# A change to a kernel

A Trainium2 kernel in Tile. Each change is traced through the code before it is run; then its result is given, and at the end why.

## The inputs

From the reference program:

~~~python
D_MODEL = 1024
BATCH = 1
SEQ = 2048
DEPTH = 1
CHUNK = 64
D_MLSTM = D_MODEL // 2
D_POOL = D_MODEL - D_MLSTM
N_HEADS = 4
HEAD_DIM = D_MLSTM // N_HEADS
CONV_WIDTH = 4
POOL_WINDOWS = (2, 4, 8, 16)
N_POOL_GROUPS = len(POOL_WINDOWS)
POOL_GROUP_DIM = D_POOL // N_POOL_GROUPS
N_EXPERT_GROUPS = 4
EXPERTS_PER_GROUP = 8
N_EXPERTS = N_EXPERT_GROUPS * EXPERTS_PER_GROUP
TOP_K = 2
D_EXPERT = D_MODEL // 2
MOE_BLOCK = 128
EPS = 1e-6
COL_U = 0
COL_V = COL_U + D_MLSTM
COL_O = COL_V + D_MLSTM
COL_I = COL_O + D_MLSTM
COL_F = COL_I + N_HEADS
COL_P = COL_F + N_HEADS
IN_COLS = COL_P + D_POOL
kernel_name = "hybrid_mlstm_pool_hmoe_block"
_drawn_inputs = setup_inputs
def setup_inputs(seed: int = 0) -> dict:
    key = jax.random.key(seed)
    ks = jax.random.split(key, 28)
    L = DEPTH
    def nrm(k, shape, scale):
        return jax.random.normal(k, shape, jnp.float32) * scale
    return {
        'x': nrm(ks[0], (BATCH, SEQ, D_MODEL), 1.0),
        'c': nrm(ks[1], (BATCH, D_MODEL), 1.0),
        'ada_w': nrm(ks[2], (L, D_MODEL, 6 * D_MODEL), D_MODEL ** -0.5),
        'ada_b': nrm(ks[3], (L, 6 * D_MODEL), 0.02),
        'norm1_g': 1.0 + nrm(ks[4], (L, D_MODEL), 0.02),
        'w_in': nrm(ks[5], (L, D_MODEL, IN_COLS), D_MODEL ** -0.5),
        'conv_w': nrm(ks[6], (L, CONV_WIDTH, D_MLSTM), CONV_WIDTH ** -0.5),
        'conv_b': nrm(ks[7], (L, D_MLSTM), 0.02),
        'w_q': nrm(ks[8], (L, N_HEADS, HEAD_DIM, HEAD_DIM), HEAD_DIM ** -0.5),
        'w_k': nrm(ks[9], (L, N_HEADS, HEAD_DIM, HEAD_DIM), HEAD_DIM ** -0.5),
        'b_igate': nrm(ks[10], (L, N_HEADS), 0.1),
        'b_fgate': jnp.linspace(3.0, 6.0, N_HEADS, dtype=jnp.float32)[None, :] + nrm(ks[11], (L, N_HEADS), 0.1),
        'mlstm_norm_g': 1.0 + nrm(ks[12], (L, D_MLSTM), 0.02),
        'mlstm_skip': 1.0 + nrm(ks[13], (L, D_MLSTM), 0.1),
        'w_pool': nrm(ks[14], (L, N_POOL_GROUPS, POOL_GROUP_DIM, POOL_GROUP_DIM), POOL_GROUP_DIM ** -0.5),
        'b_pool': nrm(ks[15], (L, D_POOL), 0.02),
        'pool_scale': 1.0 + nrm(ks[16], (L, D_POOL), 0.1),
        'w_out': nrm(ks[17], (L, D_MODEL, D_MODEL), D_MODEL ** -0.5),
        'norm2_g': 1.0 + nrm(ks[18], (L, D_MODEL), 0.02),
        'w_router_group': nrm(ks[19], (L, D_MODEL, N_EXPERT_GROUPS), D_MODEL ** -0.5),
        'b_router_group': nrm(ks[20], (L, N_EXPERT_GROUPS), 0.01),
        'w_router_expert': nrm(ks[21], (L, D_MODEL, N_EXPERTS), D_MODEL ** -0.5),
        'b_router_expert': nrm(ks[22], (L, N_EXPERTS), 0.01),
        'w_expert_gate': nrm(ks[23], (L, N_EXPERTS, D_MODEL, D_EXPERT), D_MODEL ** -0.5),
        'w_expert_up': nrm(ks[24], (L, N_EXPERTS, D_MODEL, D_EXPERT), D_MODEL ** -0.5),
        'w_expert_down': nrm(ks[25], (L, N_EXPERTS, D_EXPERT, D_MODEL), D_EXPERT ** -0.5),
        'final_g': 1.0 + nrm(ks[26], (D_MODEL,), 0.02),
    }
def setup_inputs(seed=0):
    import zlib
    import numpy as np
    out = dict(_drawn_inputs(seed))
    spreads = {}
    factors = {'b_igate': 200.0,
     'mlstm_norm_g': 3.791,
     'b_pool': 3.513,
     'b_router_group': 14.089,
     'b_router_expert': 15.047,
     'final_g': 21.64,
     'norm2_g': 2.682}
    for name, (base, spread) in spreads.items():
        noise = np.random.default_rng([zlib.crc32(name.encode()), seed]).standard_normal(out[name].shape)
        drawn = base * np.exp(spread * noise) if base else spread * noise
        out[name] = jnp.asarray(drawn.astype(out[name].dtype))
    for name, factor in factors.items():
        out[name] = (out[name] * factor).astype(out[name].dtype)
    return out
~~~

## The kernel

This version passes the check below. Parts that the changes do not touch are left out, as marked.

~~~python
from contextlib import ExitStack
import concourse.bass as bass
import concourse.tile as tile
from concourse import mybir
from concourse.bass import ds
from concourse._compat import with_exitstack
F32 = mybir.dt.float32
F32R = mybir.dt.float32r
BF16 = mybir.dt.bfloat16
I32 = mybir.dt.int32
AF = mybir.ActivationFunctionType
OP = mybir.AluOpType
AX = mybir.AxisListType
PSUM = bass.MemoryType.PSUM
DRAM = bass.MemoryType.DRAM
P = 128
T = 2048
D = 1024
DM = 512
NH = 4
DH = 128
EPS = 1e-6
NE = 32
NGR = 4
EPG = 8
DE = 512
KT = D // P
CH = 512
NT = CH // P
NC = T // CH
CAP = T
BIG = 3.0e38
COL_U, COL_V, COL_O, COL_I, COL_P = 0, 512, 1024, 1536, 1544
WINDOWS = (2, 4, 8, 16)
HALO = 15
NB = 3
def bc(ap, shape):
    return ap.to_broadcast(shape)
def row_ap(ap, n, parts=P):
    return bass.AP(tensor=ap.tensor, offset=ap.offset, ap=[[0, parts], [1, n]])
@with_exitstack
def body(ctx, tc, x, c, ada_w, ada_b, norm1_g, w_in, conv_w, conv_b, w_q, w_k, b_igate, b_fgate,
# ... lines 43 to 45 left out
    V, S, G, PE, SP = nc.vector, nc.scalar, nc.gpsimd, nc.tensor, nc.sync
    x2 = x.rearrange("b s d -> (b s) d")
    o2 = out.rearrange("b s d -> (b s) d")
    dram = ctx.enter_context(tc.tile_pool(name="dram", bufs=1, space=DRAM))
    acc = dram.tile([T, D], F32, name="acc")
    h2d = dram.tile([T, D], F32, name="h2d")
    table = dram.tile([NE * CAP, 2], F32, name="table")
    const = ctx.enter_context(tc.tile_pool(name="const", bufs=1))
    ident = const.tile([P, P], F32, name="ident")
    V.memset(ident, 1.0)
    G.affine_select(ident, ident, pattern=[[-1, P]], compare_op=OP.is_equal, fill=0.0, base=0, channel_multiplier=1)
    gfd = dram.tile([1, D], F32, name="gfd")
    mad = dram.tile([NC, 2, NH, 2, NT // 2, P], F32, name="mad")
    base_e = const.tile([P, NE], F32, name="base_e")
    G.iota(base_e, pattern=[[CAP, NE]], base=0, channel_multiplier=0, allow_small_or_imprecise_dtypes=True)
    carry = const.tile([P, NE], F32, name="carry")
    V.tensor_copy(carry, base_e)
    cnt_i = const.tile([P, NE], I32, name="cnt_i")
    def rsqrt(pool, v, shape, name):
        y = pool.tile(shape, F32, name=name)
        t = pool.tile(shape, F32, name=name + "_t")
        V.tensor_scalar(y.bitcast(I32), v.bitcast(I32), -0.5, 1597463007.0, op0=OP.mult, op1=OP.add)
        for _ in range(3):
            V.scalar_tensor_tensor(t, v, -0.5, y, op0=OP.mult, op1=OP.mult)
            V.tensor_tensor(t, t, y, op=OP.mult)
            V.scalar_tensor_tensor(y, t, 1.5, y, op0=OP.add, op1=OP.mult)
        return y
    def split(hi, lo, src, lo_eng=None):
        S.activation(hi, src, AF.Copy)
        (lo_eng or V).tensor_tensor(lo, src, hi.bitcast(F32), op=OP.subtract)
    with ExitStack() as actx:
        ca = actx.enter_context(tc.tile_pool(name="ca", bufs=1))
        wk = actx.enter_context(tc.tile_pool(name="wk", bufs=2))
        small = actx.enter_context(tc.tile_pool(name="small", bufs=2))
        ps = actx.enter_context(tc.tile_pool(name="ps", bufs=4, space=PSUM))
        def big(shape):
            return ps.tile(shape, F32, name="big", tag="big", bufs=4)
        def sm(shape):
            return ps.tile(shape, F32, name="sm", tag="sm", bufs=4)
        cc = ca.tile([P, KT], F32, name="cc")
        SP.dma_start(cc, c.rearrange("b (p j) -> p (b j)", p=P))
        n1 = ca.tile([P, KT], F32, name="n1")
        SP.dma_start(n1, norm1_g[0].rearrange("(p j) -> p j", p=P))
        ab = ca.tile([P, 2, KT], F32, name="ab")
        SP.dma_start(ab, bass.AP(tensor=ada_b.tensor, offset=ada_b.offset, ap=[[KT, P], [D, 2], [1, KT]]))
        silc = ca.tile([P, KT], F32, name="silc")
        S.activation(silc, cc, AF.Silu)
        ones = ca.tile([P, P], F32, name="ones")
        V.memset(ones, 1.0)
        A1 = ca.tile([P, KT], F32, name="A1")
        B1 = ca.tile([P, KT], F32, name="B1")
        A2 = ca.tile([P, D], F32, name="A2")
        B2 = ca.tile([P, D], F32, name="B2")
        gate_a = ca.tile([P, D], F32, name="gate_a")
        aw = ada_w[0].rearrange("(p j) n -> p j n", j=KT)
        def ada_sum(six, a):
            for j in range(KT):
                w = wk.tile([P, D], F32, name="adaw", tag="h2", bufs=2)
                SP.dma_start(w, aw[:, j, six * D:(six + 1) * D])
                s = silc[:, j:j + 1]
                if j == 0:
                    V.tensor_scalar(a, w, s, None, op0=OP.mult)
                else:
                    V.scalar_tensor_tensor(a, w, s, a, op0=OP.mult, op1=OP.add)
                yield
        def ada_col(six, dst, bias, g):
            a = wk.tile([P, D], F32, name="adaacc", tag="h2T", bufs=1)
            yield from ada_sum(six, a)
            pc = sm([P, KT])
            for j in range(KT):
                PE.matmul(pc[:, j:j + 1], a[:, j::KT], ones[:, 0:1], start=True, stop=True)
            V.tensor_tensor(dst, pc, bias, op=OP.add)
            if g is not None:
                V.scalar_tensor_tensor(dst, dst, 1.0, g, op0=OP.add, op1=OP.mult)
            yield
        def ada_row(six, dst, g):
            yield from ada_sum(six, dst)
            for hf in range(2):
                s = slice(hf * 512, hf * 512 + 512)
                b = wk.tile([P, 512], F32, name="adab", tag="xrh", bufs=2)
                SP.dma_start(b, row_ap(ada_b[0, six * D + hf * 512:six * D + hf * 512 + 512], 512))
                pr = sm([P, 512])
                PE.matmul(pr, ones, dst[:, s], start=True, stop=True)
                V.tensor_tensor(dst[:, s], pr, b, op=OP.add)
                if g is not None:
                    gr = wk.tile([P, 512], F32, name="adag", tag="x1h", bufs=3)
                    SP.dma_start(gr, row_ap(g[hf * 512:hf * 512 + 512], 512))
                    V.scalar_tensor_tensor(dst[:, s], dst[:, s], 1.0, gr, op0=OP.add, op1=OP.mult)
                yield
        def ada_rest():
            yield from ada_row(2, gate_a, None)
            yield from ada_row(4, A2, norm2_g[0])
            yield from ada_row(3, B2, None)
            gate_f = wk.tile([P, D], F32, name="gate_f", tag="h2T", bufs=1)
            yield from ada_row(5, gate_f, None)
            SP.dma_start(gfd, gate_f[0:1, :])
            yield
        xqs = {}
        def load_x(ch):
            if ch >= NC:
                return
            for t in range(NT):
                xq = wk.tile([P, D], F32, name="xq", bufs=NT)
                r = (ch * NT + t) * P
                SP.dma_start(xq, x2[r:r + P, :])
                xqs[ch, t] = xq
        load_x(0)
        for _ in ada_col(1, A1, ab[:, 1, :], n1):
            pass
        for _ in ada_col(0, B1, ab[:, 0, :], None):
            pass
        wq_s = ca.tile([P, NH, DH], F32, name="wq_s")
        wk_s = ca.tile([P, NH, DH], F32, name="wk_s")
        wp_s = ca.tile([P, NH, DH], F32, name="wp_s")
# ... lines 160 to 163 left out
        vrow = wk.tile([36, P], F32, name="vrow", tag="t2k", bufs=3)
# ... lines 165 to 169 left out
        vec = ca.tile([P, 9, 4], F32, name="vec")
        V.tensor_copy(vec.rearrange("p a b -> p (a b)"), vps)
        cw, cb, ng, sk, bp, pscl = vec[:, 0:4, :], vec[:, 4, :], vec[:, 5, :], vec[:, 6, :], vec[:, 7, :], vec[:, 8, :]
        bps = ca.tile([P, 4], F32, name="bps")
        V.tensor_tensor(bps, bp, pscl, op=OP.mult)
        bi = ca.tile([NH, 1], F32, name="bi")
        bf = ca.tile([NH, 1], F32, name="bf")
        S.dma_start(bi, b_igate.rearrange("l h -> h l"))
        S.dma_start(bf, b_fgate.rearrange("l h -> h l"))
        wif = ca.tile([P, KT, 8], F32, name="wif")
        wi = w_in[0].rearrange("(p j) n -> p j n", j=KT)
        S.dma_start(wif, wi[:, :, COL_I:COL_I + 8])
        wr = ca.tile([P, KT, 36], F32, name="wr")
        S.dma_start(wr[:, :, 0:4], w_rg[0].rearrange("(p j) n -> p j n", j=KT))
        S.dma_start(wr[:, :, 4:36], w_re[0].rearrange("(p j) n -> p j n", j=KT))
        br = ca.tile([P, 36], F32, name="br")
        S.dma_start(br[:, 0:4], row_ap(b_rg, 4))
        S.dma_start(br[:, 4:36], row_ap(b_re, 32))
        pen = ca.tile([P, P], F32, name="pen")
        V.memset(pen, 0.0)
        G.affine_select(pen, pen, pattern=[[1, P]], compare_op=OP.is_ge, fill=1.0e30, base=0, channel_multiplier=-1)
        upper = ca.tile([P, P], BF16, name="upper")
        V.memset(upper, 1.0)
        G.affine_select(upper, upper, pattern=[[1, P]], compare_op=OP.is_gt, fill=0.0, base=0, channel_multiplier=-1)
        onesb = ca.tile([P, P], BF16, name="onesb")
        V.memset(onesb, 1.0)
        one4 = ca.tile([NH, P], F32, name="one4")
        V.memset(one4, 1.0)
        i4m = ca.tile([P, NGR], F32, name="i4m")
        G.iota(i4m, pattern=[[1, NGR]], base=0, channel_multiplier=0, allow_small_or_imprecise_dtypes=True)
        i8m = ca.tile([P, EPG], F32, name="i8m")
        G.iota(i8m, pattern=[[1, EPG]], base=0, channel_multiplier=0, allow_small_or_imprecise_dtypes=True)
        iott = ca.tile([P, T // P], F32, name="iott")
        G.iota(iott, pattern=[[P, T // P]], base=0, channel_multiplier=1, allow_small_or_imprecise_dtypes=True)
        wcor = ca.tile([P, NGR, HALO + 1], F32, name="wcor")
# ... lines 205 to 208 left out
        fill = wk.tile([P, P, 2], F32, name="fill", tag="t2k", bufs=3)
# ... lines 210 to 214 left out
        u = ca.tile([P, NH, 3 + CH], F32, name="u")
        V.memset(u[:, :, 0:3], 0.0)
        uc = ca.tile([P, NH, CH], F32, name="uc")
        pt = ca.tile([P, NH, HALO + CH], F32, name="pt")
        V.memset(pt[:, :, 0:HALO], 0.0)
        so = u[:, :, 3:3 + CH]
        utail = ca.tile([P, NH, 3], F32, name="utail")
        ptail = ca.tile([P, NH, HALO], F32, name="ptail")
        v1 = ca.tile([P, NT, NH, DH + 1], F32, name="v1")
        V.memset(v1[:, :, :, DH:DH + 1], 1.0)
        C = ca.tile([P, NH, DH + 1], F32, name="C")
        V.memset(C, 0.0)
        mx = ca.tile([NH, 1 + CH // 2], F32, name="mx")
        V.memset(mx[:, 0:1], 0.0)
        hh = ca.tile([P, KT, CH], F32R, name="hh")
        hl = ca.tile([P, KT, CH], F32R, name="hl")
        HK = KT // 2
        def mm3(out_, ah, al, bh, bl, first, last):
            PE.matmul(out_, ah, bh, start=first, stop=False)
            PE.matmul(out_, ah, bl, start=False, stop=False)
            PE.matmul(out_, al, bh, start=False, stop=last)
        def unit_list(ch):
            for vh in range(2):
                for kh in range(2):
                    yield "v", vh, kh
            for kind in "upo":
                for g in range(2):
                    for kh in range(2):
                        yield kind, g, kh
            for hf in range(2):
                for kk in (2, 3, 0, 1):
                    yield "w", hf, kk
        cols_of = {"u": COL_U, "p": COL_P, "o": COL_O, "v": COL_V}
        raw_q, unit_q = [], []
        def fetch(spec):
            kind, g, kh = spec
            ks = slice(kh * HK, (kh + 1) * HK)
            if kind == "w":
                raw = wk.tile([P, 2, 512], F32, name="wraw", tag="wraw", bufs=2)
                SP.dma_start(raw, w_out[0, kh * 2 * P:(kh + 1) * 2 * P, g * 512:g * 512 + 512]
                             .rearrange("(i p) n -> p i n", p=P))
            else:
                w = 264 if (kind, g) == ("v", 0) else 256
                raw = wk.tile([P, HK, w], F32, name="wraw", tag="wraw", bufs=2)
                c0 = cols_of[kind] + g * 256
# ... lines 260 to 263 left out
        def prepare():
            raw = raw_q.pop(0)
            hi = wk.tile(list(raw.shape), F32R, name="whi", tag="whi", bufs=2)
            lo = wk.tile(list(raw.shape), F32R, name="wlo", tag="wlo", bufs=2)
            split(hi, lo, raw)
            unit_q.append((hi, lo))
        specs = [s_ for ch in range(NC) for s_ in unit_list(ch)]
        pos = [0, 0]
        def next_unit():
            while pos[0] < len(specs) and pos[0] < pos[1] + 3:
                fetch(specs[pos[0]])
                pos[0] += 1
            while raw_q and len(unit_q) < 2:
                prepare()
                if pos[0] < len(specs):
                    fetch(specs[pos[0]])
                    pos[0] += 1
            pos[1] += 1
            return unit_q.pop(0)
        STEP = 6
        class Counter:
            n = 0
        def tick(n=3):
            Counter.n += n
            if Counter.n >= STEP:
                Counter.n = 0
                return True
            return False
        def in_v(ch, vh, ifc):
            w = 264 if vh == 0 else 256
            pb = [big([P, w]) for _ in range(NT)]
            for kh in range(2):
                hi, lo = next_unit()
                for t in range(NT):
                    for k in range(HK):
                        kk = kh * HK + k
                        mm3(pb[t], hh[:, kk, t * P:(t + 1) * P], hl[:, kk, t * P:(t + 1) * P],
                            hi[:, k, :], lo[:, k, :], kk == 0, kk == KT - 1)
                        if tick(1.5):
                            yield
# ... lines 304 to 307 left out
        def in_w(evac):
            pb = [big([P, CH]) for _ in range(2)]
            for kh in range(2):
                hi, lo = next_unit()
                for b in range(2):
                    for k in range(HK):
                        kk = kh * HK + k
                        mm3(pb[b], hi[:, k, b * P:(b + 1) * P], lo[:, k, b * P:(b + 1) * P],
                            hh[:, kk, :], hl[:, kk, :], kk == 0, kk == KT - 1)
                        if tick():
# ... lines 318 to 320 left out
        def ev_u(b, p_):
            S.activation(u[:, b, 3:3 + CH], p_, AF.Copy)
        def ev_p(b, p_):
            S.activation(pt[:, b, HALO:HALO + CH], p_, AF.Copy)
        def ev_o(b, p_):
            S.activation(so[:, b, :], p_, AF.Tanh, scale=0.5)
            V.tensor_scalar(so[:, b, :], so[:, b, :], 0.5, 0.5, op0=OP.mult, op1=OP.add)
        def out_w(ch, hf, ss, need_y):
            cs = slice(hf * 512, hf * 512 + 512)
            pb = [big([P, 512]) for _ in range(NT)]
            xr = {}
            for n, kk in enumerate((2, 3, 0, 1)):
                if n == 2:
                    need_y()
                hi, lo = next_unit()
                for i in range(2):
                    k = kk * 2 + i
                    src = so[:, k, :] if k < 4 else pt[:, k - 4, HALO:HALO + CH]
                    yh = wk.tile([P, CH], F32R, name="yh", bufs=2)
                    yl = wk.tile([P, CH], F32R, name="yl", bufs=2)
                    split(yh, yl, src)
                    for t in range(NT):
                        mm3(pb[t], yh[:, t * P:(t + 1) * P], yl[:, t * P:(t + 1) * P], hi[:, i, :], lo[:, i, :],
                            n == 0 and i == 0, n == 3 and i == 1)
                        if tick():
                            yield
            for t in range(NT):
                r = (ch * NT + t) * P
                xr = wk.tile([P, 512], F32, name="xrh", bufs=2)
                SP.dma_start(xr, x2[r:r + P, cs])
                x1 = wk.tile([P, 512], F32, name="x1h", bufs=3)
                V.tensor_tensor(x1, pb[t], gate_a[:, cs], op=OP.mult)
                G.tensor_tensor(x1, x1, xr, op=OP.add)
                SP.dma_start(acc[r:r + P, cs], x1)
                junk = wk.tile([P, 512], BF16, name="junk2", bufs=1)
                S.activation(junk, x1, AF.Square, accum_out=ss[:, t, hf:hf + 1])
        def make_hT(ch):
            ss = small.tile([P, NT], F32, name="ss1")
            xs = [xqs[ch, t] for t in range(NT)]
            for t in range(NT):
                junk = wk.tile([P, D], BF16, name="junk", tag="t2k", bufs=3)
# ... lines 362 to 367 left out
            for j in range(KT):
# ... lines 369 to 371 left out
                hf = wk.tile([P, CH], F32, name="hf", tag="t2k", bufs=3)
                S.activation(hf, p_, AF.Identity, scale=A1[:, j:j + 1], bias=B1[:, j:j + 1])
                V.tensor_copy(hh[:, j, :], hf)
                V.tensor_tensor(hl[:, j, :], hf, hh[:, j, :].bitcast(F32), op=OP.subtract)
                yield
        RT = 2
        RW = RT * P
        def rows(ch, ifc, res):
            for t0 in range(0, NT, RT):
# ... lines 381 to 384 left out
                ir = small.tile([NH, RW], F32, name="ir", bufs=1)
                fr = small.tile([NH, RW], F32, name="fr", tag="fr", bufs=1)
                lf = small.tile([NH, RW], F32, name="lf", bufs=1)
                br_ = small.tile([NH, RT, P], F32, name="brow", bufs=1)
                ma = small.tile([NH, 2, RT, P], F32, name="ma", bufs=1)
# ... lines 390 to 408 left out
                ws = small.tile([NH, RT, P], F32, name="wsr", tag="fr", bufs=1)
# ... lines 410 to 421 left out
                cols = small.tile([P, RT, 3, NH], F32, name="cols", bufs=4)
# ... lines 423 to 425 left out
        def conv():
            for h in range(NH):
                V.tensor_scalar(uc[:, h, :], u[:, h, 0:CH], cw[:, 0, h:h + 1], None, op0=OP.mult)
                for j in range(1, 4):
                    V.scalar_tensor_tensor(uc[:, h, :], u[:, h, j:j + CH], cw[:, j, h:h + 1], uc[:, h, :],
                                           op0=OP.mult, op1=OP.add)
                yield
            V.tensor_copy(utail, u[:, :, CH:CH + 3])
            V.tensor_copy(u[:, :, 0:3], utail)
            for h in range(NH):
                S.activation(uc[:, h, :], uc[:, h, :], AF.Silu, bias=cb[:, h:h + 1])
            yield
        def mlstm(ch, res):
            late = None
            for t in range(NT):
                cols = res[t // RT][:, t % RT]
                tk = slice(t * P, (t + 1) * P)
                den = small.tile([P, NH], F32, name="den")
                ssq = small.tile([P, NH], F32, name="ssq")
                bcs = wk.tile([P, NH, 2, P], F32, name="bcs", bufs=2)
# ... lines 446 to 449 left out
                for hp in range(2):
# ... lines 451 to 455 left out
                    qk = wk.tile([P, 4, P], F32, name="qk", bufs=2)
                    S.activation(qk, pqk, AF.Copy)
                    qks.append(qk)
                    Dm = wk.tile([P, 2, P], F32, name="Dm", bufs=2)
# ... lines 460 to 469 left out
                for hp in range(2):
# ... lines 471 to 476 left out
                    qs = wk.tile([P, 2, P], F32, name="qs", bufs=2)
                    V.tensor_tensor(qs, qk[:, 0:2, :], bcs[:, 2 * hp:2 * hp + 2, 1, :], op=OP.mult)
                    V.tensor_tensor(Dm, Dm, psk[:, 0:2, :], op=OP.mult)
                    kw = wk.tile([P, 2, P], F32, name="kw", bufs=2)
# ... lines 481 to 485 left out
                for hp in range(2):
# ... lines 487 to 497 left out
                    nu = wk.tile([P, 2, DH + 1], F32, name="nu", bufs=2)
                    S.activation(nu, pn, AF.Copy)
                    nus.append(nu)
                    for i in range(2):
                        h = 2 * hp + i
                        jk = wk.tile([P, DH], BF16, name="jk", bufs=1)
# ... lines 504 to 509 left out
        def mlstm_end(t, cols, nus, den, ssq):
            tk = slice(t * P, (t + 1) * P)
            V.tensor_tensor(den, den, cols[:, 2, :], op=OP.max)
            V.reciprocal(den, den)
# ... lines 514 to 518 left out
            hn = wk.tile([P, NH, P], F32, name="hn", bufs=1)
# ... lines 520 to 525 left out
            zt = wk.tile([P, NH, P], F32, name="zt", tag="t2k", bufs=3)
# ... lines 527 to 531 left out
        def y_mul():
            for h in range(NH):
                (G if h % 2 else V).tensor_tensor(so[:, h, :], so[:, h, :], uc[:, h, :], op=OP.mult)
            yield
        def pool(ch):
            V.tensor_copy(ptail, pt[:, :, CH:CH + HALO])
            n = HALO + CH
            for g, w in enumerate(WINDOWS):
                s = wk.tile([P, HALO + CH], F32, name="pl0", tag="t2k2", bufs=2)
                V.tensor_tensor(s[:, 1:n], pt[:, g, 1:n], pt[:, g, 0:n - 1], op=OP.add)
                lo, step = 1, 2
                while step < w:
                    s2 = wk.tile([P, HALO + CH], F32, name="pl1", tag="t2k2", bufs=2)
                    V.tensor_tensor(s2[:, lo + step:n], s[:, lo + step:n], s[:, lo:n - step], op=OP.add)
                    lo, step, s = lo + step, step * 2, s2
                if ch == 0:
                    V.tensor_tensor(s[:, HALO:2 * HALO + 1], s[:, HALO:2 * HALO + 1], wcor[:, g, :], op=OP.mult)
                V.scalar_tensor_tensor(s[:, HALO:n], s[:, HALO:n], 1.0 / w, pt[:, g, HALO:n], op0=OP.mult,
                                       op1=OP.subtract)
                py = sm([P, CH])
                PE.matmul(py, wp_s[:, g, :], s[:, HALO:n], start=True, stop=True)
                S.activation(pt[:, g, HALO:n], py, AF.Identity, scale=pscl[:, g:g + 1], bias=bps[:, g:g + 1])
                yield
        def second(ch, ss2):
            ss = small.tile([P, NT], F32, name="ss2s")
# ... lines 557 to 560 left out
            lg = small.tile([P, NT, 36], F32, name="lg")
            for t in range(NT):
                r = (ch * NT + t) * P
                h2 = wk.tile([P, D], F32, name="h2", tag="h2", bufs=2)
# ... lines 565 to 568 left out
                h2T = wk.tile([P, KT, P], F32, name="h2T", bufs=1)
# ... lines 570 to 582 left out
        def first_max(vals, n, iota, name):
            m = small.tile([P, NT, 1], F32, name=name + "m", bufs=1)
            V.tensor_reduce(m, vals, axis=AX.X, op=OP.max)
            k = small.tile([P, NT, n], F32, name=name + "k", bufs=1)
            V.tensor_tensor(k, vals, bc(m, [P, NT, n]), op=OP.is_equal)
            V.scalar_tensor_tensor(k, k, -16.0, bc(iota[:, None, :], [P, NT, n]), op0=OP.mult, op1=OP.add)
            kmin = small.tile([P, NT, 1], F32, name=name + "n", bufs=1)
            V.tensor_reduce(kmin, k, axis=AX.X, op=OP.min)
            V.tensor_tensor(k, k, bc(kmin, [P, NT, n]), op=OP.is_equal)
            return k, m
        scats = []
        def route(ch, lg):
            ge = lg[:, :, 0:NGR]
            og, gm = first_max(ge, NGR, i4m, "g")
            eg = small.tile([P, NT, NGR], F32, name="eg", bufs=1)
            V.tensor_tensor(eg, ge, bc(gm, [P, NT, NGR]), op=OP.subtract)
            S.activation(eg, eg, AF.Exp)
            gg = small.tile([P, NT, 1], F32, name="gg", bufs=1)
# ... lines 601 to 604 left out
            se = small.tile([P, NT, NGR, EPG], F32, name="se", bufs=1)
            es = small.tile([P, NT, EPG], F32, name="es", bufs=1)
# ... lines 607 to 613 left out
            e2 = small.tile([P, NT, EPG], F32, name="e2", bufs=1)
# ... lines 615 to 617 left out
            pay = small.tile([P, NT, 2, 2], F32, name="pay")
            dl = small.tile([P, NT, 1], F32, name="dl", bufs=1)
            V.tensor_tensor(dl, m2, m1, op=OP.subtract)
            S.activation(dl, dl, AF.Exp)
            dn = small.tile([P, NT, 1], F32, name="dn", bufs=1)
# ... lines 623 to 630 left out
            oh = small.tile([P, 2, NT, NGR, EPG], F32, name="oh", bufs=1)
# ... lines 632 to 636 left out
            ob = small.tile([P, NT, NE], BF16, name="ob", bufs=1)
# ... lines 638 to 640 left out
            for t in range(NT + 1):
                for t2 in range(min(t + 1, NT)):
                    PE.matmul(pr[:, t, :], upper if t2 == t else onesb, ob[:, t2, :], start=(t2 == 0),
                              stop=(t2 == min(t, NT - 1)))
            rk = small.tile([P, NT, NE], F32, name="rk", bufs=1)
            V.tensor_tensor(rk, pr[:, 0:NT, :], bc(carry[:, None, :], [P, NT, NE]), op=OP.add)
            V.tensor_tensor(carry, pr[:, NT, :], carry, op=OP.add)
            sl = small.tile([P, 2, NT], F32, name="sl", bufs=1)
# ... lines 649 to 651 left out
            si = small.tile([P, 2, NT], I32, name="si")
# ... lines 653 to 663 left out
        def step():
            while side:
                try:
                    next(side[0])
                    return
                except StopIteration:
                    side.pop(0)
        def finish(*gens):
            while any(g in side for g in gens):
                step()
        def dense(gen, every=1):
            n = 0
            for _ in gen:
                n += 1
                if n % every == 0:
                    step()
        for _ in make_hT(0):
            pass
        ss2 = None
        for ch in range(NC):
            load_x(ch + 1)
            if ch == 0:
                side.append(ada_rest())
            else:
                side.append(second(ch - 1, ss2))
            ifc = small.tile([P, NT, 8], F32, name="ifc")
# ... lines 690 to 712 left out
            ss2 = small.tile([P, NT, 2], F32, name="ss2")
            def need_y():
                finish(ml)
                if not done:
                    for _ in y_mul():
                        pass
                    done.append(1)
            done = []
            nxt = None
            for hf in range(2):
                dense(out_w(ch, hf, ss2, need_y))
                if hf == 0 and ch + 1 < NC:
                    nxt = make_hT(ch + 1)
                    side.insert(0, nxt)
            finish(*side)
        side.append(second(NC - 1, ss2))
        finish(*side)
        V.tensor_tensor(carry, carry, base_e, op=OP.subtract)
        V.tensor_copy(cnt_i, carry)
    lst = const.tile([1, 2 * NE + 1], I32, name="llist")
    def late_blocks(lp):
        nb = lp.tile([1, NE], F32, name="lnb")
        inc = lp.tile([1, NE], F32, name="linc")
        one = lp.tile([1, NE], F32, name="lone")
        jj = lp.tile([1, NE], F32, name="ljj")
        le = lp.tile([1, NE, NE], F32, name="lle")
        ej = lp.tile([1, NE], F32, name="lej")
        bj = lp.tile([1, NE], F32, name="lbj")
        V.memset(nb, 0.0)
        V.memset(one, 1.0)
        for b in range(NB, CAP // P):
            V.scalar_tensor_tensor(nb, carry[0:1, :], float(b * P), nb, op0=OP.is_gt, op1=OP.add)
        V.tensor_tensor_scan(inc, one, nb, 0.0, op0=OP.mult, op1=OP.add)
        V.tensor_scalar(jj, base_e[0:1, :], 1.0 / CAP, None, op0=OP.mult)
        V.tensor_tensor(le, bc(inc[:, None, :], [1, NE, NE]), bc(jj[:, :, None], [1, NE, NE]), op=OP.is_le)
        V.tensor_reduce(ej, le, axis=AX.X, op=OP.add)
        V.tensor_scalar(ej, ej, float(NE - 1), None, op0=OP.min)
        V.tensor_tensor(le, le, bc(nb[:, None, :], [1, NE, NE]), op=OP.mult)
        V.tensor_reduce(bj, le, axis=AX.X, op=OP.add)
        V.tensor_tensor(bj, jj, bj, op=OP.subtract)
        V.tensor_scalar(bj, bj, float(NB), float(CAP // P - 1), op0=OP.add, op1=OP.min)
        V.tensor_copy(lst[:, 0:NE], ej)
        V.tensor_copy(lst[:, NE:2 * NE], bj)
        V.tensor_copy(lst[:, 2 * NE:2 * NE + 1], inc[:, NE - 1:NE])
    with ExitStack() as mctx:
        cm = mctx.enter_context(tc.tile_pool(name="cm", bufs=1))
        wb = mctx.enter_context(tc.tile_pool(name="wb", bufs=2))
        ps = mctx.enter_context(tc.tile_pool(name="psm", bufs=2, space=PSUM))
        cnt = [nc.values_load(cnt_i[0:1, e:e + 1], min_val=0, max_val=CAP) for e in range(NE)]
        tab = table.rearrange("(e b p) k -> b e (p k)", b=CAP // P, p=P)
        tb = cm.tile([NB * NE, 2 * P], F32, name="tb")
        for b in range(NB):
            SP.dma_start(tb[b * NE:(b + 1) * NE, :], tab[b])
        tp = ps.tile([P, 2, NB * NE], F32, name="pxt", tag="pxt", bufs=2)
        for i in range(2):
            PE.transpose(tp[:, i, :], tb[:, i::2], ident[:NB * NE, :NB * NE])
        gts = cm.tile([P, NB * NE], F32, name="gts")
        V.tensor_copy(gts, tp[:, 1, :])
        gix = cm.tile([P, NB * NE], I32, name="gix")
        six = cm.tile([P, NB * NE], I32, name="six")
        V.tensor_copy(six, tp[:, 0, :])
        lim = cm.tile([P, NB, NE], F32, name="lim")
        for b in range(NB):
            V.tensor_scalar(lim[:, b, :], carry, float(b * P) if b else -1.0, float(T + 1), op0=OP.is_le, op1=OP.mult)
        tkf = cm.tile([P, NB * NE], F32, name="tkf")
        V.scalar_tensor_tensor(tkf, lim.rearrange("p b e -> p (b e)"), float(T - 1), tp[:, 0, :], op0=OP.add,
                               op1=OP.min)
        V.tensor_copy(gix, tkf)
        gate_f = cm.tile([P, D], F32, name="gate_f")
        SP.dma_start(gate_f, bass.AP(tensor=gfd.tensor, offset=gfd.offset, ap=[[0, P], [1, D]]))
        late_blocks(cm)
        egw = w_eg[0].rearrange("e (p j) n -> e p j n", j=KT)
        euw = w_eu[0].rearrange("e (p j) n -> e p j n", j=KT)
        edw = w_ed[0].rearrange("e (s p) n -> e p s n", p=P)
        raws, units, xgs = {}, {}, {}
        order = [g * EPG + i for i in range(EPG) for g in range(NGR)]
        def load(e):
            if e >= NE:
                return
            for m, src in enumerate((egw[order[e]], euw[order[e]], edw[order[e]])):
                n = 4 if m < 2 else 2
                for h in range(2):
                    raw = wb.tile([P, n, 2048 // n], F32, name="eraw", tag="eraw", bufs=6)
                    SP.dma_start(raw, src[:, h * n:(h + 1) * n, :])
                    raws[e, m, h] = raw
        def split_w(e, m, qs=range(4)):
            if e >= NE:
                return
            n, w = (2, 512) if m < 2 else (1, 1024)
            for q in qs:
                hi = wb.tile([P, n, w], F32R, name="ehi", tag=f"ehi{m}{q}", bufs=1)
                lo = wb.tile([P, n, w], F32R, name="elo", tag=f"elo{m}{q}", bufs=1)
                split(hi, lo, raws[e, m, q // 2][:, (q % 2) * n:(q % 2 + 1) * n, :], G if q == 3 else V)
                units[e, m, q] = hi, lo
        def gather(e):
            if e >= NE:
                return
            for b in range(NB):
                q = b * NE + order[e]
                xg = wb.tile([P, D], F32, name="xg", tag="xg" if b == 0 else "xgl", bufs=2 if b == 0 else 2)
                G.indirect_dma_start(out=xg, out_offset=None, in_=h2d[:, :], bounds_check=T - 1, oob_is_err=False,
                                     in_offset=bass.IndirectOffsetOnAxis(ap=gix[:, q:q + 1], axis=0))
                xgs[e, b] = xg
        def x_t(e, b):
            xg = xgs[e, b]
            xh = wb.tile([P, KT, P], F32R, name="xh", bufs=2)
            xl = wb.tile([P, KT, P], F32R, name="xl", bufs=2)
            for q in range(2):
                p_ = ps.tile([P, 4, P], F32, name="pxt", tag="pxt", bufs=2)
                for j in range(4):
                    PE.transpose(p_[:, j, :], xg[:, q * 4 + j::KT], ident)
                s = slice(q * 4, q * 4 + 4)
                S.activation(xh[:, s, :], p_, AF.Copy)
                V.tensor_tensor(xl[:, s, :], p_, xh[:, s, :].bitcast(F32), op=OP.subtract)
            return xh, xl
        def mm3(out_, ah, al, bh, bl, first, last):
            PE.matmul(out_, ah, bh, start=first, stop=False)
            PE.matmul(out_, ah, bl, start=False, stop=False)
            PE.matmul(out_, al, bh, start=False, stop=last)
        def core(e, b, x, after=None):
            xh, xl = x
            q = b * NE + order[e]
            after = after or (lambda m: None)
            pg = ps.tile([P, DE], F32, name="pg", bufs=1)
            for k in range(KT):
                hi, lo = units[e, 0, k // 2]
                mm3(pg, xh[:, k, :], xl[:, k, :], hi[:, k % 2, :], lo[:, k % 2, :], k == 0, k == KT - 1)
            a = wb.tile([P, DE], F32, name="act", bufs=1)
            S.activation(a, pg, AF.Silu)
            after(0)
            ah = wb.tile([P, 4, P], F32R, name="ah", bufs=1)
            al = wb.tile([P, 4, P], F32R, name="al", bufs=1)
            for h in range(2):
                cs = slice(h * 256, h * 256 + 256)
                pu = ps.tile([P, 256], F32, name="pu", bufs=2)
                for k in range(KT):
                    hi, lo = units[e, 1, k // 2]
                    mm3(pu, xh[:, k, :], xl[:, k, :], hi[:, k % 2, cs], lo[:, k % 2, cs], k == 0, k == KT - 1)
                V.tensor_tensor(a[:, cs], a[:, cs], pu, op=OP.mult)
            after(1)
            py = [ps.tile([P, 512], F32, name=f"py{hf}", bufs=1) for hf in range(2)]
            for h in range(2):
                p_ = ps.tile([P, 2, P], F32, name="pat", bufs=1)
                for j in range(2):
                    PE.transpose(p_[:, j, :], a[:, (2 * h + j) * P:(2 * h + j + 1) * P], ident)
                s = slice(2 * h, 2 * h + 2)
                S.activation(ah[:, s, :], p_, AF.Copy)
                V.tensor_tensor(al[:, s, :], p_, ah[:, s, :].bitcast(F32), op=OP.subtract)
                after(2 + h)
                for k in (2 * h, 2 * h + 1):
                    hi, lo = units[e, 2, k]
                    for hf in range(2):
                        cs = slice(hf * 512, hf * 512 + 512)
                        mm3(py[hf], ah[:, k, :], al[:, k, :], hi[:, 0, cs], lo[:, 0, cs], k == 0, k == 3)
            y = wb.tile([P, D], F32, name="y", bufs=2)
            for hf in range(2):
                cs = slice(hf * 512, hf * 512 + 512)
                V.scalar_tensor_tensor(y[:, cs], py[hf], gts[:, q:q + 1], gate_f[:, cs], op0=OP.mult, op1=OP.mult)
            after(4)
            G.indirect_dma_start(out=acc[:, :], out_offset=bass.IndirectOffsetOnAxis(ap=six[:, q:q + 1], axis=0),
                                 in_=y, in_offset=None, bounds_check=T - 1, oob_is_err=False, compute_op=OP.add)
        load(0)
        for m in range(3):
            split_w(0, m)
        gather(0)
        x0 = x_t(0, 0)
        load(1)
        for e in range(NE):
            gather(e + 1)
            for b in range(NB - 1, 0, -1):
                with tc.If(cnt[order[e]] > b * P):
                    core(e, b, x_t(e, b))
            nxt = []
            def after(m, e=e, nxt=nxt):
                if m == 0:
                    split_w(e + 1, 0)
                elif m == 1:
                    if e + 1 < NE:
                        nxt.append(x_t(e + 1, 0))
                elif m in (2, 3):
                    split_w(e + 1, 1, (0, 1) if m == 2 else (2, 3))
                else:
                    split_w(e + 1, 2)
                    load(e + 2)
            core(e, 0, x0, after)
            x0 = nxt[0] if nxt else None
    n_late = nc.values_load(lst[0:1, 2 * NE:2 * NE + 1], min_val=0, max_val=NE)
    with tc.If(n_late > 0):
        with ExitStack() as lctx:
            lb = lctx.enter_context(tc.tile_pool(name="lb", bufs=1))
            lw = lctx.enter_context(tc.tile_pool(name="lw", bufs=2))
            ps = lctx.enter_context(tc.tile_pool(name="psl", bufs=1, space=PSUM))
            gate_l = lb.tile([P, D], F32, name="gate_l")
            SP.dma_start(gate_l, bass.AP(tensor=gfd.tensor, offset=gfd.offset, ap=[[0, P], [1, D]]))
            wgr = w_eg[0].rearrange("e (p j) n -> e p (j n)", j=KT)
            wur = w_eu[0].rearrange("e (p j) n -> e p (j n)", j=KT)
            wdr = w_ed[0].rearrange("e (p j) n -> e p (j n)", j=4)
            tbl = table.rearrange("(e b p) k -> (e b) p k", b=CAP // P, p=P)
            with tc.For_i(0, n_late, 1) as j:
                ev = nc.values_load(lst[0:1, ds(j, 1)], engines=(mybir.EngineType.SP,), min_val=0, max_val=NE - 1)
                bv = nc.values_load(lst[0:1, ds(j + NE, 1)], engines=(mybir.EngineType.SP,), min_val=0,
                                    max_val=CAP // P - 1)
                sl = lb.tile([P, 2], F32, name="lsl")
                SP.dma_start(sl, tbl[ds(ev * (CAP // P) + bv, 1)].rearrange("a p k -> (a p) k"))
                gi = lb.tile([P, 1], I32, name="lgi")
                si = lb.tile([P, 1], I32, name="lsi")
                tf = lb.tile([P, 1], F32, name="ltf")
                V.tensor_copy(si, sl[:, 0:1])
                V.tensor_scalar(tf, sl[:, 0:1], float(T - 1), None, op0=OP.min)
                V.tensor_copy(gi, tf)
                xg = lb.tile([P, D], F32, name="lxg")
                G.indirect_dma_start(out=xg, out_offset=None, in_=h2d[:, :],
                                     in_offset=bass.IndirectOffsetOnAxis(ap=gi[:, 0:1], axis=0))
                xh = lb.tile([P, KT, P], F32R, name="lxh")
                xl = lb.tile([P, KT, P], F32R, name="lxl")
                for q in range(2):
                    p_ = ps.tile([P, 4, P], F32, name="lpx")
                    for i in range(4):
                        PE.transpose(p_[:, i, :], xg[:, q * 4 + i::KT], ident)
                    s = slice(q * 4, q * 4 + 4)
                    S.activation(xh[:, s, :], p_, AF.Copy)
                    V.tensor_tensor(xl[:, s, :], p_, xh[:, s, :].bitcast(F32), op=OP.subtract)
                def part(src, k, n):
                    raw = lw.tile([P, 1, 512], F32, name="lraw")
                    SP.dma_start(raw, src[ds(ev, 1), :, k * 512:(k + 1) * 512].rearrange("a p n -> p a n"))
                    hi = lw.tile([P, 512], F32R, name="lhi")
                    lo = lw.tile([P, 512], F32R, name="llo")
                    split(hi, lo, raw[:, 0, :])
                    return hi, lo
                pgu = [ps.tile([P, DE], F32, name=f"lp{m}") for m in range(2)]
                for m, src in enumerate((wgr, wur)):
                    for k in range(KT):
                        hi, lo = part(src, k, 512)
                        PE.matmul(pgu[m], xh[:, k, :], hi, start=k == 0, stop=False)
                        PE.matmul(pgu[m], xh[:, k, :], lo, start=False, stop=False)
                        PE.matmul(pgu[m], xl[:, k, :], hi, start=False, stop=k == KT - 1)
                a = lb.tile([P, DE], F32, name="lact")
                S.activation(a, pgu[0], AF.Silu)
                V.tensor_tensor(a, a, pgu[1], op=OP.mult)
                p_ = ps.tile([P, 4, P], F32, name="lpx")
                for i in range(4):
                    PE.transpose(p_[:, i, :], a[:, i::4], ident)
                ah = lb.tile([P, 4, P], F32R, name="lah")
                al = lb.tile([P, 4, P], F32R, name="lal")
                S.activation(ah, p_, AF.Copy)
                V.tensor_tensor(al, p_, ah.bitcast(F32), op=OP.subtract)
                y = lb.tile([P, D], F32, name="ly")
                for hf in range(2):
                    cs = slice(hf * 512, hf * 512 + 512)
                    py = ps.tile([P, 512], F32, name="lpy")
                    for k in range(4):
                        hi, lo = part(wdr, 2 * k + hf, 512)
                        PE.matmul(py, ah[:, k, :], hi, start=k == 0, stop=False)
                        PE.matmul(py, ah[:, k, :], lo, start=False, stop=False)
                        PE.matmul(py, al[:, k, :], hi, start=False, stop=k == 3)
                    V.scalar_tensor_tensor(y[:, cs], py, sl[:, 1:2], gate_l[:, cs], op0=OP.mult, op1=OP.mult)
                G.indirect_dma_start(out=acc[:, :], out_offset=bass.IndirectOffsetOnAxis(ap=si[:, 0:1], axis=0),
                                     in_=y, in_offset=None, bounds_check=T - 1, oob_is_err=False,
                                     compute_op=OP.add)
    with ExitStack() as fctx:
        fp = fctx.enter_context(tc.tile_pool(name="fp", bufs=3))
        fg = fp.tile([P, D], F32, name="fg", bufs=1)
        S.dma_start(fg, row_ap(final_g, D))
        for t0 in range(0, T // P, 2):
            n = 2
            xt_ = fp.tile([P, n, D], F32, name="xf", bufs=4)
            SP.dma_start(xt_, acc[t0 * P:(t0 + n) * P, :].rearrange("(a p) d -> p a d", p=P))
            ss = fp.tile([P, n], F32, name="ssf")
            for i in range(n):
                jf = fp.tile([P, D], BF16, name="jf", bufs=2)
# ... lines 983 to 988 left out
_INS = ['x', 'c', 'ada_w', 'ada_b', 'norm1_g', 'w_in', 'conv_w', 'conv_b', 'w_q', 'w_k', 'b_igate', 'b_fgate',
# ... lines 990 to 992 left out
_OUTS = [((1, 2048, 1024), 'float32')]
def kernel(**inputs):
# ... lines 995 to 1001 left out
    for name in _INS:
        a = _np.ascontiguousarray(inputs[name])
        arrays[f"in_{name}_dram"] = a
        args.append(nc.dram_tensor(f"in_{name}_dram", a.shape, _mybir.dt.from_np(a.dtype), kind="ExternalInput").ap())
    for i, (shape, dtype) in enumerate(_OUTS):
        dt = _mybir.dt.from_np(_np.dtype(dtype))
        args.append(nc.dram_tensor(f"out_{i}_dram", shape, dt, kind="ExternalOutput").ap())
    with _tile.TileContext(nc) as tc:
        body(tc, *args)
    r = _run(nc, [arrays], core_ids=[0])
    return r.results[0]["out_0_dram"]
~~~

## The check

Each version is built for the chip and then run in the instruction-level simulator with its race detector on. The run must end, and the outputs must be finite and agree with the reference within bounds. A version can fail by a data race, a semaphore race, a deadlock, NaN or inf, wrong values, a read of memory that it has not written, or a refusal by the build. The simulator fills memory that was never written with NaN and refuses most reads of bytes that still belong to an earlier tile. Tile gives a tile its slot at its first write; tiles of one tag take their slots in the order in which the code first writes them, while other ready work may be reordered; a deadlock over slots is found when the kernel is built. The race detector takes semaphore waits and drains, with what follows from them, as order. Queue order serves between TensorE's matmuls and transposes, except in the row-tile case below; on another engine it does not order a compute instruction's write after an earlier compute instruction's read, whatever the distance. It also counts as data races, when nothing orders them, two engines on one PSUM bank and 32-partition quadrant, reads included; two matmuls from different row tiles of one tiling mode into one bank and quadrant; and two Pool instructions in which different Q7 cores both read or both write the same 16 partitions, the cores being counted from each operand's start partition. A wait on an engine's compute instruction covers its earlier compute instructions. Most reads of SBUF or PSUM bytes last written under another tensor's name are refused, padding included.

## Change 1, to the kernel above

~~~diff
--- before.py
+++ after.py
@@ -800,8 +800,8 @@
                 return
             n, w = (2, 512) if m < 2 else (1, 1024)
             for q in qs:
-                hi = wb.tile([P, n, w], F32R, name="ehi", tag=f"ehi{m}{q}", bufs=1)
-                lo = wb.tile([P, n, w], F32R, name="elo", tag=f"elo{m}{q}", bufs=1)
+                hi = wb.tile([P, n, w], F32R, name="ehi", tag=f"ehi{m}{q}", bufs=2 if (m, q) == (2, 3) else 1)
+                lo = wb.tile([P, n, w], F32R, name="elo", tag=f"elo{m}{q}", bufs=2 if (m, q) == (2, 3) else 1)
                 split(hi, lo, raws[e, m, q // 2][:, (q % 2) * n:(q % 2 + 1) * n, :], G if q == 3 else V)
                 units[e, m, q] = hi, lo
         def gather(e):
@@ -809,7 +809,7 @@
                 return
             for b in range(NB):
                 q = b * NE + order[e]
-                xg = wb.tile([P, D], F32, name="xg", tag="xg" if b == 0 else "xgl", bufs=2 if b == 0 else 2)
+                xg = wb.tile([P, D], F32, name="xg", tag="xg" if b == 0 else f"xg{b}", bufs=2 if b == 0 else 1)
                 G.indirect_dma_start(out=xg, out_offset=None, in_=h2d[:, :], bounds_check=T - 1, oob_is_err=False,
                                      in_offset=bass.IndirectOffsetOnAxis(ap=gix[:, q:q + 1], axis=0))
                 xgs[e, b] = xg
@@ -834,37 +834,51 @@
             q = b * NE + order[e]
             after = after or (lambda m: None)
             pg = ps.tile([P, DE], F32, name="pg", bufs=1)
-            for k in range(KT):
-                hi, lo = units[e, 0, k // 2]
-                mm3(pg, xh[:, k, :], xl[:, k, :], hi[:, k % 2, :], lo[:, k % 2, :], k == 0, k == KT - 1)
             a = wb.tile([P, DE], F32, name="act", bufs=1)
-            S.activation(a, pg, AF.Silu)
-            after(0)
             ah = wb.tile([P, 4, P], F32R, name="ah", bufs=1)
             al = wb.tile([P, 4, P], F32R, name="al", bufs=1)
-            for h in range(2):
+            pus = [ps.tile([P, 256], F32, name="pu", bufs=2) for _ in range(2)]
+            py = [ps.tile([P, 512], F32, name=f"py{hf}", bufs=1) for hf in range(2)]
+            def up(h, k0, k1):
                 cs = slice(h * 256, h * 256 + 256)
-                pu = ps.tile([P, 256], F32, name="pu", bufs=2)
-                for k in range(KT):
+                for k in range(k0, k1):
                     hi, lo = units[e, 1, k // 2]
-                    mm3(pu, xh[:, k, :], xl[:, k, :], hi[:, k % 2, cs], lo[:, k % 2, cs], k == 0, k == KT - 1)
-                V.tensor_tensor(a[:, cs], a[:, cs], pu, op=OP.mult)
-            after(1)
-            py = [ps.tile([P, 512], F32, name=f"py{hf}", bufs=1) for hf in range(2)]
-            for h in range(2):
+                    mm3(pus[h], xh[:, k, :], xl[:, k, :], hi[:, k % 2, cs], lo[:, k % 2, cs], k == 0, k == KT - 1)
+            def gated(h):
+                cs = slice(h * 256, h * 256 + 256)
+                V.tensor_tensor(a[:, cs], a[:, cs], pus[h], op=OP.mult)
+            def turn(h):
                 p_ = ps.tile([P, 2, P], F32, name="pat", bufs=1)
                 for j in range(2):
                     PE.transpose(p_[:, j, :], a[:, (2 * h + j) * P:(2 * h + j + 1) * P], ident)
                 s = slice(2 * h, 2 * h + 2)
                 S.activation(ah[:, s, :], p_, AF.Copy)
                 V.tensor_tensor(al[:, s, :], p_, ah[:, s, :].bitcast(F32), op=OP.subtract)
-                after(2 + h)
-                for k in (2 * h, 2 * h + 1):
-                    hi, lo = units[e, 2, k]
-                    for hf in range(2):
-                        cs = slice(hf * 512, hf * 512 + 512)
-                        mm3(py[hf], ah[:, k, :], al[:, k, :], hi[:, 0, cs], lo[:, 0, cs], k == 0, k == 3)
-            y = wb.tile([P, D], F32, name="y", bufs=2)
+            def down(k):
+                hi, lo = units[e, 2, k]
+                for hf in range(2):
+                    cs = slice(hf * 512, hf * 512 + 512)
+                    mm3(py[hf], ah[:, k, :], al[:, k, :], hi[:, 0, cs], lo[:, 0, cs], k == 0, k == 3)
+            for k in range(KT):
+                hi, lo = units[e, 0, k // 2]
+                mm3(pg, xh[:, k, :], xl[:, k, :], hi[:, k % 2, :], lo[:, k % 2, :], k == 0, k == KT - 1)
+            S.activation(a, pg, AF.Silu)
+            after(0)
+            up(0, 0, KT)
+            gated(0)
+            after(1)
+            up(1, 0, KT // 2)
+            turn(0)
+            up(1, KT // 2, KT)
+            gated(1)
+            after(2)
+            down(0)
+            turn(1)
+            after(3)
+            down(1)
+            down(2)
+            down(3)
+            y = wb.tile([P, D], F32, name="y", bufs=1)
             for hf in range(2):
                 cs = slice(hf * 512, hf * 512 + 512)
                 V.scalar_tensor_tensor(y[:, cs], py[hf], gts[:, q:q + 1], gate_f[:, cs], op0=OP.mult, op1=OP.mult)
@@ -879,18 +893,21 @@
         load(1)
         for e in range(NE):
             gather(e + 1)
-            for b in range(NB - 1, 0, -1):
-                with tc.If(cnt[order[e]] > b * P):
-                    core(e, b, x_t(e, b))
+            with tc.If(cnt[order[e]] > P):
+                with tc.If(cnt[order[e]] > 2 * P):
+                    core(e, 2, x_t(e, 2))
+                core(e, 1, x_t(e, 1))
             nxt = []
             def after(m, e=e, nxt=nxt):
                 if m == 0:
-                    split_w(e + 1, 0)
+                    split_w(e + 1, 0, (0, 1))
                 elif m == 1:
+                    split_w(e + 1, 0, (2, 3))
+                elif m == 2:
                     if e + 1 < NE:
                         nxt.append(x_t(e + 1, 0))
-                elif m in (2, 3):
-                    split_w(e + 1, 1, (0, 1) if m == 2 else (2, 3))
+                elif m == 3:
+                    split_w(e + 1, 1)
                 else:
                     split_w(e + 1, 2)
                     load(e + 2)
~~~

### Trace

1. The diff, in its order.
   - `split_w`: tags `ehi23` and `elo23` go from one slot to two; the other 22 tags stay at one.
   - `gather`: tag `xgl` (2 slots) becomes `xg1` and `xg2` (1 slot each).
   - `core`: `pus`, `py`, `a`, `ah`, `al` are named at the top; the gate, up, transpose and down phases are split into `up`, `gated`, `turn`, `down` and interleaved. PSUM tags are `pg`, `pu`, `py0`, `py1`, `pat`.
   - `y`: 2 slots become 1.
   - Expert loop: the two sibling `tc.If` become nested, `> P` outside and `> 2 * P` inside.
   - `after`: the calls to `split_w` and `x_t` are spread anew over m = 0..4.

2. SBUF space, bytes per partition.
   - `wb`: `eraw` 6×8192 = 49152. Weight splits: 24 tags × 4096 = 98304, plus two extra slots 8192 = 106496. `xg` 8192; `xg1`+`xg2` 8192; `xh`+`xl` 4×4096 = 16384; `act` 2048; `ah`+`al` 4096; `y` 4096. Sum 198656.
   - `cm`: `tb` 1024; `gts`, `gix`, `six`, `lim`, `tkf` 5×384 = 1920; `gate_f` 4096; in `late_blocks` six rows of 128 = 768 and `lle` 4096. Sum 11904.
   - `const`: `ident` 512, `base_e`, `carry`, `cnt_i` 384, `llist` 260 padded to 288. Sum 1184.
   - Total 211744. The Trainium skill's SBUF page gives about 208 KiB usable after the descriptor scratch, 212992. About 1,200 bytes remain. The fit is tight, and a small hidden reservation would still have to exceed that figure to matter. `ca`, `wk` and `small` close before this phase.

3. PSUM. `pxt` 2, `pg` 1, `pu` 2, `py0` 1, `py1` 1, `pat` 1: eight banks, as available. `tp` is `[P, 2, 96]`, 768 bytes, in a `pxt` slot. The number of slots did not move.

4. Is `xg1` with one slot a cycle? In iteration 0, `gather(1)` is traced before `core(0, 1, x_t(0, 1))`, and its b=1 write needs the slot of `xgs[0, 1]`, which the transposes inside the If still read. The write is deferred until that read has been placed. Nothing in the body of the If reads `xgs[1, 1]`; its first reader is in iteration 1. The dependency runs gather(1,1) after x_t(0,1) after gather(0,1), with no way back. The b=0 gather uses the two-slot tag `xg`, whose (0,0) was read by `x0`.
   The former two slots of `xgl` held (0,1) and (0,2), so an early gather for expert 1 already had to wait for one of them. The new wait differs only in which read frees it. Middle trip e=15: (16,2) waits for x_t(15,2) in the inner If, and is first read in iteration 16. Last trip e=31: `gather(32)` returns. No cycle.

5. Does the nesting change which blocks run? A count of 300: outer 300 > 128, inner 300 > 256, blocks 2 and 1 run. Count 200: only block 1. Count 100: neither. This equals the old pair. A skipped block with count ≤ b·P has `gix` left at the table's value through `lim`, and no transposes read that `xg` slot. Block order remains 2, 1, 0.

6. `xh` and `xl` have two slots. `x0` for e holds one until `core(e, 0, ...)`. `x_t(e, 2)` takes the other, is finished by `core(e, 2)`, then `x_t(e, 1)` takes it, then `x_t(e+1, 0)` in `after(2)`. Three users in turn on one slot, each with all its predecessor's readers earlier in the trace. `x_t(e+1, 0)` sits between `up(1, ...)` and `down(0)`, needing only `pxt` in PSUM. It closes.

7. Values in the new `core`. `S.activation(a, pg, AF.Silu)` writes all 512 columns. `gated(0)` multiplies 0..255 by `pus[0]`, complete after `up(0, 0, KT)`. `turn(0)` transposes blocks 0 and 1, columns 0..255, already gated. `up(1, 0, 4)` and `up(1, 4, 8)` cover k = 0..7, start at k=0, stop at k=7. `gated(1)` covers 256..511, and `turn(1)` follows it, with blocks 2 and 3. `down(0)` and `down(1)` read `ah` blocks 0,1 from `turn(0)`; `down(2)` and `down(3)` read 2,3 from `turn(1)`. All present under their own tile names.

8. Does a start flag wipe an open sum? `turn(0)` transposes into `pat` while `pus[1]` is open. The skill's PSUM page limits the clearing to the bank written, with its quadrants. `pat` and `pu` are separate banks, as tiles are padded to a bank. `turn(1)` runs while `py0` and `py1` are open after `down(0)`: again other banks. Also `x_t(e+1, 0)` goes to `pxt`. Each `py` bank gets start once, at k=0.

9. Bank conflicts. `gated(0)` reads the bank of `pus[0]` on VectorE while TensorE may fill `pus[1]`: another bank. In `turn`, ScalarE reads `pat` and VectorE reads it afterwards, since the subtract needs `ah[:, s, :]`. `turn(1)` opens a new `pat` tile in the single slot, so its transposes wait for both reads. Closed by slot release. VectorE has only one PSUM input in each instruction, so the operands are legal.

10. Weights overwritten too early? `after(0)` rewrites tags `00`, `01` and `after(1)` tags `02`, `03`: their readers, the `pg` matmuls, all precede. `after(3)` calls `split_w(e + 1, 1)`, all four units; the last reader is `up(1, KT // 2, KT)`, earlier. `after(4)` rewrites m=2 after `down(3)`. With two slots, `ehi23` for e+1 uses the other one, while `units` keys include e. At e=31 every `split_w(32, ...)` returns at once and `nxt` stays empty.

11. `eraw`, six slots. `load(e + 2)` needs six raw tiles of e+1 released. Their readers are `split_w(e+1, 0)` in two parts, `(e+1, 1)` and `(e+1, 2)`, every one traced before `load(e + 2)`. Unit ranges (0,1) and (2,3) together equal four. No raw tile is left unread.

12. `y` with one slot: the next block's `V.scalar_tensor_tensor(y...)` must wait until the previous scatter has read `y`. The DMA's completion semaphore gives that, and that scatter depends on nothing from the next block. The scatters into `acc` share one DRAM tile and are ordered by tracked dependencies, as accumulation needs. The wait costs time only.

13. Left-out lines of `route`, `second` and others feed `table`, `carry` and `h2d`; the diff does not alter those names or their uses.

14. Weighing. The riskiest new access is the gather into one-slot `xg1` and `xg2` before the conditional reads of the previous expert; it closes because the readers inside the If never need the new gather. Next is the space total, which fits by about 1.2 KiB. The start flags and the halves of `a` check out. The forecast is a pass, with residual doubt on space and on nested conditionals.

Verdict before the run: it passes the check (chance of passing: 80 in 100).

### Result

The version deadlocked.

~~~text
DeadlockException: Deadlock detected!
Tile xg_8876 (needed by I-8879, InstDMACopy from kernel.py::813) is waiting for a slot of tag 'xg1' of pool 'wb' (bufs=1); all of that tag's slots are held by xg_8836.
Tile xg_8880 (needed by I-8883, InstDMACopy from kernel.py::813) is waiting for a slot of tag 'xg2' of pool 'wb' (bufs=1); all of that tag's slots are held by xg_8840.
Tile xg_9854 (needed by I-9857, InstDMACopy from kernel.py::813) is waiting for a slot of tag 'xg' (without tag= or offset=, a tile's tag is its name) of pool 'wb' (bufs=2); all of that tag's slots are held by xg_8872, xg_9363.
Tile xh_8886 (needed by I-8884, BassTileConditionalBlock from kernel.py::896) is waiting for a slot of tag 'xh' (without tag= or offset=, a tile's tag is its name) of pool 'wb' (bufs=2); only 1 of that tag's slots is held (by xh_8844), but this control-flow block can't start until as many are free as its body uses.
Tile ehi_9197 (needed by I-9199, InstActivation from kernel.py::74) is waiting for a slot of tag 'ehi00' of pool 'wb' (bufs=1); all of that tag's slots are held by ehi_8784.
Tile ehi_9201 (needed by I-9203, InstActivation from kernel.py::74) is waiting for a slot of tag 'ehi01' of pool 'wb' (bufs=1); all of that tag's slots are held by ehi_8788.
Tile ehi_9230 (needed by I-9232, InstActivation from kernel.py::74) is waiting for a slot of tag 'ehi02' of pool 'wb' (bufs=1); all of that tag's slots are held by ehi_8792.
Tile ehi_9234 (needed by I-9236, InstActivation from kernel.py::74) is waiting for a slot of tag 'ehi03' of pool 'wb' (bufs=1); all of that tag's slots are held by ehi_8796.
Tile ehi_9295 (needed by I-9297, InstActivation from kernel.py::74) is waiting for a slot of tag 'ehi10' of pool 'wb' (bufs=1); all of that tag's slots are held by ehi_8800.
Tile ehi_9299 (needed by I-9301, InstActivation from kernel.py::74) is waiting for a slot of tag 'ehi11' of pool 'wb' (bufs=1); all of that tag's slots are held by ehi_8804.
[cut]
~~~

## Trying a fix

The root line of the message is `xh_8886`, wanted by block I-8884 at line 896, the outer `tc.If(cnt[order[e]] > P)`. Tag `xh` has two slots, and `xh_8844`, the tile of `x0`, keeps one until `core(e, 0, x0, after)`, which is traced after the block. The nested body makes two `xh` tiles, by `x_t(e, 2)` and `x_t(e, 1)`, and the block starts only with both slots free. One is free, so it never starts. The `xg1`, `xg2`, `xg` and `ehi` waits printed before the cut follow from it. A repair must let each block ask for one `xh` and one `xl`. Third slots would add 8192 bytes where about 1,200 remain; two sibling blocks need no space.

~~~diff
--- before.py
+++ after.py
@@ -894,8 +894,7 @@
         for e in range(NE):
             gather(e + 1)
-            with tc.If(cnt[order[e]] > P):
-                with tc.If(cnt[order[e]] > 2 * P):
-                    core(e, 2, x_t(e, 2))
-                core(e, 1, x_t(e, 1))
+            for b in range(NB - 1, 0, -1):
+                with tc.If(cnt[order[e]] > b * P):
+                    core(e, b, x_t(e, b))
             nxt = []
             def after(m, e=e, nxt=nxt):
~~~

Each block now asks for one `xh` and one `xl` beside those of `x0`. Its two `pxt`, two `pu` and single `pg`, `py0`, `py1`, `pat`, `act` and `y` slots are held by nothing that outlives the block. `xg1` and `xg2` are freed by the readers in the blocks, and neither block needs the next gather. The tile sizes do not move, so the total stays 211744 of about 212,800 bytes. What remains is that thin margin and a second fault behind the first in the interleaved `core`. Chance of passing: 86 in 100.

The patched version passed the check.

The run confirms that sibling blocks let the build finish, with `xg1`, `xg2` and `y` at one slot and the interleaved `core` kept; the patched version was not run on a chip. The patch cures the fault for the check. It gives up the nesting, so both counts are tested for each expert. Third `xh` and `xl` slots, paid for by returning `ehi23` and `elo23` to one, would fit by the same arithmetic; that was not run. So the sentence that a repair must let each block ask for one `xh` and one `xl` was too strong: a third slot of each would leave two free beside the pair of `x0`.

## Why change 1 failed

The rule comes from the message: for a tag whose tiles are all made in its body, as `xh` here, a control-flow block starts only when as many slots of the tag are free as its whole body uses. The two `xh` tiles of the nested body follow one another, yet the block asked for both slots of the tag. That need is no plain count of tiles: each sibling body makes two `pat` tiles on one slot, by `turn(0)` and `turn(1)`, and the patched version passed. Both fit a need that is the number of tiles, up to the number of the tag's slots. Before the change, each sibling body made one pair of `xh` and `xl`, which fitted beside the pair that `x0` held.

On a chip. The build stops while the instructions are being ordered, so no program exists and nothing reaches a chip.

The trace in hindsight. Step 6 went wrong. It had the right objects and closed with "Three users in turn on one slot". That assumed slots are taken tile by tile inside a conditional, as in straight code. The nested block is one scheduling unit that needs its slots before it starts.

Step 5 checked which blocks run for counts of 300, 200 and 100, and their order, but not the slots. Equal conditions say nothing of slot demand, and step 14 left only "residual doubt" on nested conditionals.

Step 14 called the one-slot gather the riskiest access. Step 4's claim of no cycle held: the patched version passed with the gathers still early and `xg1` and `xg2` at one slot each. The byte sums of step 2 recount correctly to 211744.

To carry over. When Tile conditionals are merged or nested, count for each tag the slots that the whole outer body uses, which the runs above fit as its tiles up to the tag's number of slots, and compare with the slots left by other tiles, which the body does not use and which stay live across the block, such as an operand prepared earlier and read after it.
